# A change to a kernel

A Trainium2 kernel in raw Bass. Each change is traced through the code before it is run; then its result is given, and at the end why.

## The inputs

From the reference program:

~~~python
D_MODEL = 2048
BATCH = 1
SEQ = 512
DEPTH = 1
DEC_BATCH = 8
DEC_SEQ = 8
PAST_LEN = 2048
PAGE_SIZE = 128
A_WINDOWS = (128, 512, 2048)
A_DILATIONS = (1, 4, 16)
A_GROUPS = 3
A_HEADS = 8
A_HEAD_DIM = 128
A_WIDTH = A_HEADS * A_HEAD_DIM
A_QBLOCK = 128
ATT_SCALE = A_HEAD_DIM ** -0.5
SSM_D_INNER = D_MODEL
SSM_HEAD_DIM = 64
SSM_HEADS = SSM_D_INNER // SSM_HEAD_DIM
SSM_GROUPS = 8
SSM_D_STATE = 128
SSM_CONV_W = 4
SSM_CHUNK = 128
SSM_CONV_DIM = SSM_D_INNER + 2 * SSM_GROUPS * SSM_D_STATE
QKV_WIDTH = A_GROUPS * A_WIDTH
IN_SPLITS = (QKV_WIDTH, QKV_WIDTH, QKV_WIDTH, A_WIDTH, SSM_D_INNER, SSM_CONV_DIM, SSM_HEADS, D_MODEL, D_MODEL)
IN_WIDTH = sum(IN_SPLITS)
NORM_EPS = 1e-6
kernel_name = "hybrid_dilated_attn_ssd_step"
_drawn_inputs = setup_inputs
def setup_inputs(seed: int = 0) -> dict:
    key = jax.random.key(seed)
    ks = jax.random.split(key, 24)
    f32 = jnp.float32
    def nrm(k, shape, s):
        return jax.random.normal(k, shape, f32) * s
    wb = [min(w, PAST_LEN) for w in A_WINDOWS]
    kv_shape = lambda n: (DEPTH, DEC_BATCH, n, 2, A_HEADS, A_HEAD_DIM)
    dt0 = jnp.exp(jax.random.uniform(ks[15], (DEPTH, SSM_HEADS), f32, np.log(1e-3), np.log(1e-1)))
    return {
        "x_prompt": nrm(ks[0], (BATCH, SEQ, D_MODEL), 1.0),
        "x_sample": nrm(ks[1], (DEC_BATCH, DEC_SEQ, D_MODEL), 1.0),
        "cache_a_w128": nrm(ks[2], kv_shape(wb[0]), 1.0),
        "cache_a_w512": nrm(ks[3], kv_shape(wb[1]), 1.0),
        "cache_a_w2048": nrm(ks[4], kv_shape(wb[2]), 1.0),
        "state_conv": nrm(ks[5], (DEPTH, DEC_BATCH, SSM_CONV_W - 1, SSM_CONV_DIM), 1.0),
        "state_ssm": nrm(ks[6], (DEPTH, DEC_BATCH, SSM_HEADS, SSM_HEAD_DIM, SSM_D_STATE), 0.1),
        "c_prompt": nrm(ks[7], (BATCH, D_MODEL), 1.0),
        "c_sample": nrm(ks[8], (DEC_BATCH, D_MODEL), 1.0),
        "w_ada": nrm(ks[9], (DEPTH, D_MODEL, 3 * D_MODEL), 0.2 * D_MODEL ** -0.5),
        "b_ada": nrm(ks[10], (DEPTH, 3 * D_MODEL), 0.01),
        "g_pre": 1.0 + nrm(ks[11], (DEPTH, D_MODEL), 0.05),
        "g_post": 1.0 + nrm(ks[12], (DEPTH, D_MODEL), 0.05),
        "w_in": nrm(ks[13], (DEPTH, D_MODEL, IN_WIDTH), D_MODEL ** -0.5),
        "conv_w": nrm(ks[14], (DEPTH, SSM_CONV_W, SSM_CONV_DIM), SSM_CONV_W ** -0.5),
        "conv_b": nrm(ks[16], (DEPTH, SSM_CONV_DIM), 0.01),
        "dt_bias": dt0 + jnp.log(-jnp.expm1(-dt0)),
        "a_log": jnp.log(jax.random.uniform(ks[17], (DEPTH, SSM_HEADS), f32, 1.0, 16.0)),
        "d_skip": 1.0 + nrm(ks[18], (DEPTH, SSM_HEADS), 0.05),
        "g_ssm": 1.0 + nrm(ks[19], (DEPTH, SSM_D_INNER), 0.05),
        "w_o_a": nrm(ks[20], (DEPTH, A_WIDTH, D_MODEL), A_WIDTH ** -0.5),
        "w_o_b": nrm(ks[21], (DEPTH, SSM_D_INNER, D_MODEL), SSM_D_INNER ** -0.5),
        "w_o": nrm(ks[22], (DEPTH, D_MODEL, D_MODEL), D_MODEL ** -0.5),
    }
def setup_inputs(seed=0):
    import zlib
    import numpy as np
    out = dict(_drawn_inputs(seed))
    spreads = {}
    factors = {'g_post': 8.0, 'conv_b': 3.402, 'd_skip': 8.0, 'g_ssm': 8.0, 'w_o_a': 4.46}
    for name, (base, spread) in spreads.items():
        noise = np.random.default_rng([zlib.crc32(name.encode()), seed]).standard_normal(out[name].shape)
        drawn = base * np.exp(spread * noise) if base else spread * noise
        out[name] = __import__('jax').numpy.asarray(drawn.astype(out[name].dtype))
    for name, factor in factors.items():
        out[name] = (out[name] * factor).astype(out[name].dtype)
    return out
~~~

## The kernel

This version passes the check below. Parts that the changes do not touch are left out, as marked.

~~~python
from contextlib import ExitStack
import concourse.bass as bass
from concourse import mybir
F32 = mybir.dt.float32
F32R = mybir.dt.float32r
ACT = mybir.ActivationFunctionType
ALU = mybir.AluOpType
AX = mybir.AxisListType.X
ds = bass.ds
P = 128
D = 2048
KT = D // P
SEQ = 512
NB = 8
NT = 8
SAMP = NB * NT
TOK = SEQ + SAMP
NSEQ = 1 + NB
GROUPS = ((128, 1), (512, 4), (2048, 16))
H = 8
E = 128
AW = H * E
QKV = 3 * AW
# ... lines 24 to 26 left out
CONV = D + 2 * 8 * 128
COL_DT = COL_XBC + CONV
SH = 32
COL_R = COL_DT + SH
INW = COL_R + 2 * D
CW = 4
SG = 8
# ... lines 34 to 37 left out
SETS = [(2, c, (c,)) for c in range(8)] + [(1, c, (c, c + 4)) for c in range(4)] + [(0, 0, tuple(range(8)))]
# ... lines 39 to 69 left out
class Mem:
    def __init__(self, nc, ctx):
        self.nc, self.ctx = nc, ctx
        self.sems = []
# ... lines 74 to 77 left out
    def sem(self, name):
        if not self.sems:
            self.ctx.callback(self.nc.all_engine_barrier)
            self.ctx.callback(lambda: self.nc.clear_and_free_semaphores(self.sems))
        self.sems.append(self.nc.alloc_semaphore(name=name))
        return self.sems[-1]
    def prime(self, sems):
        engines = (self.nc.sync, self.nc.gpsimd, self.nc.scalar, self.nc.tensor, self.nc.vector)
        for i, sem in enumerate(sems):
            engines[i % len(engines)].sem_inc(sem, 1)
        self.nc.all_engine_barrier()
HEADS0 = 3 * H
BLOCK0 = HEADS0 + 7 * H + 31
UNITS = ([("q", g, h) for g in (2, 1, 0) for h in range(H)]
# ... lines 92 to 101 left out
NU = len(UNITS)
KINDS = [kind for kind, _, _ in UNITS]
# ... lines 104 to 116 left out
SLOT_OF = {entry: NADA + i if i >= INSIDE else EARLY[i] for i, entry in enumerate(STREAM)}
ENTRY = {s: entry for entry, s in SLOT_OF.items()}
ENTRY.update({s: ("a", n) for n, s in enumerate(ADA_SLOT)})
SLOT, BEFORE, LOADS = [], [], []
_next = [0, 0]
PSLOTS = 4
for _s in range(NADA + len(STREAM)):
# ... lines 124 to 135 left out
    SLOT.append(_slot)
    BEFORE.append(_before[-1] if _before else None)
    LOADS.append(len(_before) + 1)
SLOT_THIRD = min(_s for _s in range(SLOT_OF["u", BLOCK0], len(SLOT)) if SLOT[_s] == 2)
THIRD_LAST = max(_s for _s in range(SLOT_OF["u", BLOCK0]) if SLOT[_s] == 2)
def conv_tile(g, q):
    return (2 * g + q, 2 * g + q, 2 * SG + g, 3 * SG + g)[q]
def unit_cols(u):
    kind, g, n = UNITS[u]
    if kind in "qkv":
        return "qkv".index(kind) * QKV + g * AW + n * E, P
    if kind == "z":
        return COL_ZA + n * E, P
# ... lines 149 to 156 left out
    return n * P, P
STORED = [kind in "qkzrA" for kind in KINDS]
BY_CLASS = [kind in "qk" and g > 0 for kind, g, _ in UNITS]
STORES = [[sum(1 for v in range(u + 1) if v % 2 == c and STORED[v]) for u in range(NU)] for c in range(2)]
# ... lines 161 to 167 stand in the diff
DCHUNKS = [(s, c) for s in range(NSETS) for c in range(4)]
GRAINS = [(i, t) for i, (s, c) in enumerate(DCHUNKS) for t in SETS[s][2]]
FIRST = [min(n for n, (i, _) in enumerate(GRAINS) if i == j) for j in range(len(DCHUNKS))]
NGR = len(GRAINS)
NCH = len(DCHUNKS)
ATT0 = 61
PACE = 4
# ... lines 175 to 182 left out
SORDER = [(4, SEQ, SAMP)] + [(c, c * P, P) for c in range(4)]
# ... lines 184 to 188 left out
OG = 4
FIN = (0, 4, 1, 2, 3)
LAST_PAIR = [(NU - 2, 4), (NU - 2, 0), (NU - 2, 1), (NU - 1, 4), (NU - 1, 0), (NU - 1, 1), (NU - 2, 2), (NU - 1, 2), (NU - 2, 3), (NU - 1, 3)]
# ... lines 192 to 200 left out
def phase_all(nc, A, S):
    with ExitStack() as ctx:
        m = Mem(nc, ctx)
        ident, vec = m.sb("ident_sb", [P, P]), m.sb("vec", [P, 240])
        act = m.sb("act", [P, 2 * KT, TOK], F32R)
        raw = m.sb("w_raw", [P, 3, KT, P])
        wh = m.sb("w_hi", [P, 2, KT, P], F32R)
        wl = m.sb("w_lo", [P, 2, KT, P], F32R)
        ev = m.sb("ev", [P, 2, TOK])
# ... lines 210 to 218 left out
        ps_t, ps_w, ps_s = m.ps("ps_t"), m.ps("ps_w"), m.ps("ps_s", (P, 1024))
# ... lines 220 to 261 left out
        hF = ev
# ... lines 263 to 266 left out
        def slot(s):
            return fourth if SLOT[s] == 3 else raw[:, SLOT[s], :, :]
# ... lines 269 to 282 left out
        qk = side[:, 10208:13280].rearrange("p (x t) -> p x t", x=6)
        prow = side[:, 13280:13792]
        pT = side[:, 13792:14304].rearrange("p (x q) -> p x q", x=4)
        oU = side[:, 14304:15328].rearrange("p (s a e) -> p s a e", s=4, a=2)
        vP = side[:, 15328:16864].rearrange("p (x e) -> p x e", x=12)
# ... lines 288 to 293 stand in the diff
        Bt = side[:, 1280:1920].rearrange("p (c n) -> p c n", c=5)
        Bm = stacked[0:96, :].rearrange("p (a b n) -> p a b n", a=2, n=P)
        xds = side[96:P, 1920:2432].rearrange("p (a h q) -> p a h q", a=2, h=4)
        xds_high = stacked[96:P, 512:1024].rearrange("p (a h q) -> p a h q", a=2, h=4)
        dec2 = side[:, 2944:3968].rearrange("p (a h n) -> p a h n", a=2, h=4)
# ... lines 299 to 304 left out
        spare = raw[:, 2, :, :].rearrange("p k n -> p (k n)")
# ... lines 306 to 361 left out
        xT = ([raw[:, i, :, :].rearrange("p k n -> p (k n)") for i in range(3)]
# ... lines 363 to 365 left out
        o_stage, junk = ev[:, 0, 0:512], ev[:, 1, 0:512]
        o_banks = [ps_t[:, :], ps_w[:, :], Y, Z] + [acc[(O0 - 1) % 2][:, i, :] for i in range(2)]
# ... lines 368 to 370 left out
        def sems(*names):
            return [m.sem(n) for n in names]
        c_in, v_in, x_in, const_in = sems("c_in", "v_in", "x_in", "const_in")
        w_in, ra_in = sems("w_in0", "w_in1", "w_in2", "w_in3"), sems("ra_in0", "ra_in1", "ra_in2")
        c_act, c_t, v_t, set_up, pool_set = sems("c_act", "c_t", "v_t", "set_up", "pool_set")
        part_c, part_t = sems("part_c", "part_t")
        ada_used, sq_done, root_done, rstd_done, x_scaled = sems("ada_used", "sq_done", "root_done", "rstd_done", "x_scaled")
        mod_done, h_t, h_m, h_f, a_in, a_hi, a_lo = *sems("mod_done", "h_t", "h_m", "h_f"), sems("a_in0", "a_in1", "a_in2", "a_in3"), *sems("a_hi", "a_lo")
# ... lines 379 to 385 stand in the diff
        sm_m, sm_x, sm_e, sm_w = sems("sm_m", "sm_x", "sm_e", "sm_w")
        o_add, fold_t, zd_in, os_g, os_out = sems("o_add", "fold_t", "zd_in", "os_g", "os_out")
        qk_in, va_in, za_in, oa_out = sems("qk_in", "va_in", "za_in", "oa_out")
        at_sc, at_m, at_e, at_pt, at_c, at_o, at_t, at_g = sems("at_sc", "at_m", "at_e", "at_pt", "at_c", "at_o", "at_t", "at_g")
        ls_v = m.sem("ls_v")
        copied = m.sem("copied")
        dt_r, dt_d, dt_a, dt_t, dt_c, cs_out = sems("dt_r", "dt_d", "dt_a", "dt_t", "dt_c", "cs_out")
        st_in, ev_s, cv, xa_s = sems("st_in", "ev_s", "cv", "xa_s")
        sel_t, sel_c, conv_out, tt, xd, bt = sems("sel_t", "sel_c", "conv_out", "tt", "xd", "bt")
        csr_in, dd, d4, de, el, e4 = sems("csr_in0", "csr_in1"), *sems("dd", "d4", "de", "el", "e4")
        cb_t, cb_m, md, cs, xe, yt, stt, yd, sd = sems("cb_t", "cb_m", "md", "cs", "xe", "yt", "stt", "yd", "sd")
        hT_in, h0_in = sems("hT_in0", "hT_in1", "hT_in2"), sems("h0_in0", "h0_in1")
        bm, bd, xst_h, xst_l = sems("bm", "bd", "xst_h", "xst_l")
        sn_m, sn_t, sn_a, s_out = sems("sn_m", "sn_t", "sn_a", "s_out")
        st_t, st_c, p_out = sems("st_t", "st_c", "p_out")
        yz, ysq_d, ysum, ss_t, rt, yr, yn, y_out = sems("yz", "ysq_d", "ysum", "ss_t", "rt", "yr", "yn", "y_out")
        ma_d, mr_in, mr_d = m.sem("ma_d"), sems("mr_in0", "mr_in1"), m.sem("mr_d")
        rc = m.sem("rc")
        o_t, o_s, o_f, o_c, y_free, oa_free, fin_in, gg_d, f_sum, f_d, f_out = sems("o_t", "o_s", "o_f", "o_c", "y_free", "oa_free", "fin_in", "gg_d", "f_sum", "f_d", "f_out")
        xt_in = sems("xt_in0", "xt_in1", "xt_in2")
# ... lines 406 to 408 left out
        outp = [A["p_kv128"][0, 0], A["p_kv512"][0, 0], A["p_kv2048"][0, 0]]
        def step_of(half, offset):
            j = half - ATT0 - offset
            return (j // (4 * PACE), j % (4 * PACE) // PACE) if 0 <= j < 4 * H * PACE and j % PACE == 0 else None
        def head_of(half, offset):
            j = half - ATT0 - 3 * PACE - offset
            return j // (4 * PACE) if 0 <= j < 4 * H * PACE and j % (4 * PACE) == 0 else None
        def after(eng, sem, n):
            if n > 0:
                eng.wait_ge(sem, n)
        def free_bank(eng, u):
# ... lines 420 to 425 left out
            else:
                eng.wait_ge(evac, EVACS[u])
        @block.sync
        def _(sp):
            def slot_free(s):
# ... lines 431 to 434 left out
                if kind == "u":
                    sp.wait_ge(lo, 2 * n + 2)
# ... lines 437 to 443 left out
            def weights(u):
# ... lines 445 to 447 left out
                if kind == "t":
                    sp.dma_start(raw[:, SLOT[s], :, 0:SH], A["w_dt_t"].rearrange("p (k n) -> p k n", n=SH)).then_inc(w_in[SLOT[s]], 16)
                elif kind == "A":
                    sp.dma_start(slot[:, 0:KA * P], A["w_o_a_t"][n]).then_inc(w_in[SLOT[s]], 16)
                    sp.dma_start(slot[:, KA * P:KA * P + TOK], S["projT"][COL_R + n * P:COL_R + (n + 1) * P, :]).then_inc(ra_in[SLOT[s]], 16)
# ... lines 453 to 460 left out
            sp.dma_start(ident[:, :], A["ident"]).then_inc(c_in, 16)
            r = 0
            for name in ("b_ada", "g_pre", "g_ssm", "conv_b"):
                src = A[name].rearrange("a (r p) -> (a r) p", p=P)
                sp.dma_start(vrows[r:r + src.shape[0], :], src).then_inc(v_in, 16)
# ... lines 466 to 477 left out
            def gate_weights(n):
                s = SLOT_OF["g", n]
                slot_free(s)
                sp.dma_start(raw[:, SLOT[s], :, :].rearrange("p k n -> p (k n)"), A["w_gate_t"][n]).then_inc(w_in[SLOT[s]], 16)
            def query_rows(gi, a):
                for half in range(2):
                    sp.dma_start(qd[half * 64:half * 64 + 64, a, :, :].rearrange("p t e -> p (t e)"),
                                 S["rows"][0, :, gi].rearrange("p t e -> p (t e)")).then_inc(q_in[a], 16)
# ... lines 486 to 490 left out
            def new_rows(w, a, sem):
                for half in range(2):
                    sp.dma_start(kd[half * 64:half * 64 + 64, a, 0:1536].rearrange("p (g t e) -> p g t e", g=3, e=E),
                                 S["rows"][w, :, :, 4 * half:4 * half + 4, :]).then_inc(sem, 16)
            def new_queries(gi, a):
                for half in range(2):
                    sp.dma_start(qn[half * 64:half * 64 + 64, a, :, :].rearrange("p t e -> p (t e)"),
                                 S["rows"][0, :, gi].rearrange("p t e -> p (t e)")).then_inc(nq_in, 16)
# ... lines 499 to 503 left out
            def decode_loads(half):
# ... lines 505 to 529 left out
                if half == NEWS0 - 1:
                    sp.wait_ge(d_mul, 2 * NGR)
                    sp.wait_ge(smp_out, LAST_OUT[HEADS0 + 7 * H - 2])
# ... lines 533 to 548 left out
                if half == FOLD0 - 2:
                    sp.dma_start(zd.rearrange("p (h t) -> p h t", h=H),
                                 S["projT"][COL_ZA:COL_ZA + AW, SEQ:TOK].rearrange("(h e) t -> e h t", h=H)).then_inc(zd_in, 16)
                if half == FOLD0 + 2:
                    sp.wait_ge(os_g, 1)
                    sp.dma_start(S["oaT"][:, SEQ:TOK].rearrange("(h e) t -> e h t", h=H),
                                 oS.rearrange("p (h t) -> p h t", h=H)).then_inc(os_out, 16)
            def attention_loads(half):
                j = half - ATT0
                for h in range(H):
                    if j == 4 * PACE * h - 4:
                        last = HEADS0 + 7 * h + 2
                        sp.wait_ge(stored[0], 16 * STORES[0][last])
                        sp.wait_ge(stored[1], 16 * STORES[1][last])
# ... lines 563 to 569 stand in the diff
                        for gi in range(3):
                            rows = S["kvtok"][:, gi * AW + h * E:gi * AW + (h + 1) * E]
                            order = "(x p) n -> p x n" if gi == 0 else "(p x) n -> p x n"
                            sp.dma_start(vP[:, 4 * gi:4 * gi + 4, :], rows.rearrange(order, x=4)).then_inc(va_in, 16)
                    if j == 4 * PACE * h + 8:
                        last = HEADS0 + 7 * h + 6
# ... lines 576 to 578 left out
                        sp.dma_start(za, S["projT"][COL_ZA + h * E:COL_ZA + (h + 1) * E, 0:SEQ]).then_inc(za_in, 16)
            def dt_loads(half):
# ... lines 581 to 590 left out
                if half == 2 * BLOCK0 + 8:
                    sp.wait_ge(dt_d, 5)
                    sp.dma_start(S["csT"], csv).then_inc(cs_out, 16)
# ... lines 594 to 598 left out
            def log_decays(g, i):
                _, t0, n = SORDER[i]
                after(sp, d4, 7 * g + (0, 0, 3, 4, 5)[i])
                after(sp, el, 4 * g + (0, 0, 1, 1, 2)[i])
                sp.dma_start(csr2[:, i % 2, :, 0:n], S["csT"][4 * g:4 * g + 4, t0:t0 + n].unsqueeze(0).to_broadcast((P, 4, n))).then_inc(csr_in[i % 2], 16)
# ... lines 604 to 609 stand in the diff
                older = [(gg, kk) for gg in range(g + 1) for kk in range(4) if (gg, kk) < (g, k) and hT_buf(gg, kk) == hT_buf(g, k)]
                if older:
                    sp.wait_ge(yt, 5 * older[-1][0] + older[-1][1] + 1)
                spare_free(g, hT_buf(g, k))
# ... lines 614 to 621 left out
            def ssm_loads(g, o):
# ... lines 623 to 625 left out
                if o in (1, 3, 6, 8, 10):
                    log_decays(g, (1, 3, 6, 8, 10).index(o))
                if o == 3:
                    sp.wait_ge(sel_c, g + 1)
                    for dst, rows in ((A["p_conv"][0].rearrange("b k c -> (b k) c"), slice(0, 3)),
                                      (A["s_conv"][0].rearrange("b k c -> (b k) c"), slice(3, 27))):
                        for q, n in ((0, 2), (2, 1), (3, 1)):
                            c0 = conv_tile(g, q) * P
                            sp.dma_start(dst[:, c0:c0 + n * P], selr[rows, q * P:(q + n) * P]).then_inc(conv_out, 16)
# ... lines 635 to 648 left out
                if o == 21:
                    sp.wait_ge(yn, 2 * g + 2)
                    sp.dma_start(S["ynT"][2 * g * P:(2 * g + 2) * P, :].rearrange("(j p) t -> p j t", p=P), ysq).then_inc(y_out, 16)
            def y_rows(k):
                sp.wait_ge(y_out, 16 * (k // 2 + 1))
                sp.wait_ge(a_in[k % 4], 16 * (k // 4 + 2))
                sp.dma_start(y_raw(k), S["ynT"][k * P:(k + 1) * P, :]).then_inc(a_in[k % 4], 16)
            def attended_rows():
                sp.wait_ge(used, A0)
                for k in range(4, KA):
                    sp.wait_ge(a_in[k % 4], 16)
                    sp.dma_start(oL[:, k, :].bitcast(F32), S["oaT"][k * P:(k + 1) * P, :]).then_inc(a_in[k % 4], 16)
            def out_loads(half):
                if half == 2 * A0 - 4:
# ... lines 663 to 665 left out
                    for k in range(4):
                        sp.dma_start(xa2[:, 0, k, :], S["oaT"][k * P:(k + 1) * P, :]).then_inc(a_in[k], 16)
# ... lines 668 to 677 left out
                for n in range(KT):
                    if half == 2 * (B0 + n) - 1:
# ... lines 680 to 683 left out
                        sp.dma_start(mix[:, n, :], S["maT"][n * P:(n + 1) * P, :]).then_inc(mr_in[n % 2], 16)
                        sp.dma_start(rbs[:, n % KA, :], S["projT"][COL_R + D + n * P:COL_R + D + (n + 1) * P, :]).then_inc(mr_in[n % 2], 16)
                if half == 2 * O0 + 4:
# ... lines 687 to 689 left out
                    sp.dma_start(gateP, S["gate"][0:1, :].to_broadcast((P, D))).then_inc(fin_in, 16)
                    for b in range(NB):
                        sp.dma_start(gateS[b * NT:(b + 1) * NT, :], S["gate"][b + 1:b + 2, :].to_broadcast((NT, D))).then_inc(fin_in, 16)
# ... lines 693 to 733 left out
            for part in range(2):
                cols = slice(part * D // 2, (part + 1) * D // 2)
# ... lines 736 to 742 left out
        def _(pool):
# ... lines 744 to 746 left out
            def copy(gi, row, n, b):
                src = cache[gi][b:b + 1, NT + row:NT + row + n, :, :, :].rearrange("b s k h e -> (b s k h e)")
                dst = newbuf[gi][b:b + 1, row:row + n, :, :, :].rearrange("b s k h e -> (b s k h e)")
                pool.dma_start(dst.rearrange("(q x) -> q x", q=16), src.rearrange("(q x) -> q x", q=16)).then_inc(copied, 16)
            def ssm(g, o):
# ... lines 752 to 759 left out
                if o in (6, 12):
# ... lines 761 to 763 left out
                    for hh in range(2):
                        rows = slice(64 * hh, 64 * hh + 64)
# ... lines 766 to 769 left out
            def weights_low(u):
                cols = unit_cols(u)[1]
# ... lines 772 to 774 left out
                for part in range(2):
                    ks = slice(part * kt // 2, (part + 1) * kt // 2)
                    pool.wait_ge(hi, 2 * u + 1 + part)
                    dst = wh[:, u % 2, ks, SH:2 * SH] if KINDS[u] == "t" else wl[:, u % 2, ks, 0:cols]
                    nc.gpsimd.tensor_tensor(dst, raw[:, SLOT[s], ks, 0:cols],
                                            wh[:, u % 2, ks, 0:cols].bitcast(F32), ALU.subtract).then_inc(lo, 1)
            sent = 0
            weights_low(0)
            for u in range(NU):
# ... lines 784 to 789 left out
                for half in (2 * u, 2 * u + 1):
                    for g, o in ssm_steps(half):
                        if o in (4, 6, 12):
                            pool.wait_ge(lo, 2 * min(u + 2, NU))
# ... lines 794 to 797 left out
        def _(act_e):
# ... lines 799 to 818 left out
            for t in (3, 4):
                n = P if t < 4 else SAMP
                nc.scalar.activation(x[0:n, t, :], x[0:n, t, :], ACT.Copy, scale=rstd[0:n, t:t + 1]).then_inc(x_scaled, 1)
            def split_h(k):
                act_e.wait_ge(h_f, k + 1)
                nc.scalar.activation(hH[:, k, :], hF[:, k % 2, :], ACT.Copy).then_inc(a_hi, 1)
            def high(u):
                s, cols, kt = SLOT_OF["u", u], unit_cols(u)[1], depth(u)
                act_e.wait_ge(w_in[SLOT[s]], 16 * (LOADS[s]))
                if u >= 2:
                    act_e.wait_ge(used, u - 1)
                for part in range(2):
                    ks = slice(part * kt // 2, (part + 1) * kt // 2)
                    nc.scalar.activation(wh[:, u % 2, ks, 0:cols], raw[:, SLOT[s], ks, 0:cols], ACT.Copy).then_inc(hi, 1)
# ... lines 833 to 849 stand in the diff
                act_e.wait_ge(smp_t, n + 1)
                if n:
                    act_e.wait_ge(smp_out, LAST_OUT[u - 1])
                nc.scalar.activation(tokst[0:SAMP, 4, :], ps_t[0:SAMP, 0:E], ACT.Copy).then_inc(smp_c, 1)
                act_e.wait_ge(smp_c, n + 1)
                act_e.dma_start(S["rows"][w].rearrange("(b h) g t e -> h g b t e", h=H)[h, gi], tokst[0:SAMP, 4, :]).then_inc(smp_out, 16)
                if kind != "q":
                    win = GROUPS[gi][0]
                    act_e.dma_start(newbuf[gi][:, win - NT:win, w - 1, h, :], tokst[0:SAMP, 4, :]).then_inc(smp_out, 16)
            def ev_free(u):
                v = u - 2
                while v >= 0 and KINDS[v] in "stB":
                    v -= 2
                if v < 0:
                    return
# ... lines 865 to 870 stand in the diff
                elif kind == "O":
                    act_e.wait_ge(o_t, n + 1)
            def store_unit(u):
                c, (col, cols) = u % 2, unit_cols(u)
                kind, g, n = UNITS[u]
                act_e.wait_ge(used, u + 1)
                banks = acc[c][0:cols, :, 0:HALF]
                if kind == "s":
# ... lines 879 to 882 left out
                    nc.scalar.activation(zs[:, n, :].rearrange("p (a n) -> p a n", a=2), banks, ACT.Silu).then_inc(evac, 1)
                    return
                if kind == "t":
                    act_e.wait_ge(at_sc, 4 * H)
                    nc.scalar.activation(dt_raw.rearrange("p (a n) -> p a n", a=2), banks, ACT.Copy).then_inc(evac, 1)
                    act_e.wait_ge(n_mul, 6)
                    nc.scalar.activation(dt_rest.rearrange("p (a n) -> p a n", a=2), acc[c][SH:2 * SH, :, 0:HALF], ACT.Copy).then_inc(dt_r, 1)
                    return
                ev_free(u)
                func = {"z": ACT.Silu, "r": ACT.Sigmoid}.get(kind, ACT.Copy)
                if BY_CLASS[u]:
                    rows = ev[:, c, 0:SEQ].rearrange("p (r i) -> p r i", r=4)
                    for part, (i0, i1) in enumerate(((0, HALF // 4), (HALF // 4, P))):
                        nc.scalar.activation(rows[:, :, i0:i1], acc[c][:, part, 0:4 * (i1 - i0)].rearrange("p (i r) -> p r i", r=4), ACT.Copy)
                    nc.scalar.activation(ev[:, c, SEQ:TOK], acc[c][:, 1, SEQ - HALF:HALF], ACT.Copy).then_inc(evac, 1)
                else:
                    nc.scalar.activation(ev[0:cols, c, :].rearrange("p (a n) -> p a n", a=2), banks, func).then_inc(evac, 1)
                if STORED[u]:
                    act_e.wait_ge(evac, EVACS[u])
                    t = SEQ if kind in "qk" else TOK
                    act_e.dma_start(S["projT"][col:col + cols, 0:t], ev[0:cols, c, 0:t]).then_inc(stored[c], 16)
            def store_a(n):
                u = A0 + n
                act_e.wait_ge(ma_d, n + 1)
                act_e.dma_start(S["maT"][n * P:(n + 1) * P, :], ev[:, u % 2, :]).then_inc(stored[u % 2], 16)
            def attention(half):
# ... lines 909 to 911 left out
                if at := step_of(half, 0):
                    h, r = at
                    act_e.wait_ge(at_m, 5 * (4 * h + r) + 5)
                    for a in range(2):
                        cols = slice(P if a == 0 and r == 0 else 256 * a, 256 * (a + 1))
# ... lines 917 to 919 left out
                if at := step_of(half, 2):
# ... lines 921 to 924 left out
                    lo = 0 if r else 1
                    nc.scalar.activation(pT[:, lo:4, :], ps_s[:, lo * P:4 * P].rearrange("p (x q) -> p x q", q=P), ACT.Copy).then_inc(at_c, 1)
                if at := step_of(half, 4):
# ... lines 928 to 930 left out
                    nc.scalar.activation(oU[:, r, :, :], ps_w[:, 0:2 * P].rearrange("p (a e) -> p a e", a=2), ACT.Copy).then_inc(at_c, 1)
                if (h := head_of(half, 9)) is not None:
                    act_e.wait_ge(at_g, h + 1)
                    act_e.dma_start(S["oaT"][h * E:(h + 1) * E, 0:SEQ], za).then_inc(oa_out, 16)
# ... lines 935 to 957 left out
            def ssm(g, o):
# ... lines 959 to 1004 left out
                if o == 17:
                    act_e.wait_ge(st_t, g + 1)
                    nc.scalar.activation(Sout, Y[:, 0:2 * P].rearrange("p (j n) -> p j n", j=2), ACT.Copy).then_inc(st_c, 1)
# ... lines 1008 to 1016 left out
                if o == 20:
                    act_e.wait_ge(yr, 2 * g + 2)
                    for j in range(2):
                        nc.scalar.activation(ysq[:, j, :], yT[:, j, :], ACT.Copy, scale=vec[:, 64 + 2 * g + j:65 + 2 * g + j]).then_inc(yn, 1)
            def split_oa():
                act_e.wait_ge(used, A0)
                for k in range(KA):
# ... lines 1024 to 1026 left out
                    src = xa2[:, 0, k, :] if k < 4 else oL[:, k, :].bitcast(F32)
                    nc.scalar.activation(oH[:, k, :], src, ACT.Copy).then_inc(a_hi, 1)
            def split_y(k):
# ... lines 1030 to 1034 left out
                nc.scalar.activation(y_high(k), y_raw(k), ACT.Copy).then_inc(a_hi, 1)
            def split_m(n):
# ... lines 1037 to 1041 left out
                nc.scalar.activation(m_high(n), mix[:, n, :], ACT.Copy).then_inc(a_hi, 1)
            def sample_out(g):
                act_e.wait_ge(o_t, 4 * g + 1)
                after(act_e, o_f, g)
                nc.scalar.activation(o_stage, s_banks[g % 2], ACT.Copy).then_inc(o_s, 1)
# ... lines 1047 to 1052 left out
            def last_square(t):
                i, n = FIN.index(t), P if t < 4 else SAMP
# ... lines 1055 to 1060 left out
                if k == 0:
                    high(0)
                if k == LAG - 2:
                    high(1)
                split_h(k)
# ... lines 1066 to 1073 stand in the diff
                    for n in range(KA):
                        split_m(n)
                if u == O0:
                    high(O0 + 1)
                    for n in range(KA, KT):
# ... lines 1079 to 1090 left out
                if KINDS[u] not in "ABO":
# ... lines 1092 to 1097 left out
                elif group >= 0:
                    sample_out(group)
                    squares(group, 0)
                    squares(group, 1)
                if u + 2 < NU and u + 1 not in (A0, O0):
# ... lines 1103 to 1108 stand in the diff
                for g, o in ssm_steps(2 * u + 1):
                    ssm(g, o)
                if 0 <= group < OG - 1:
                    for t in (2, 3, 4):
                        squares(group, t)
            act_e.wait_ge(tok_out, HEAD_OUT[NU - 1])
            act_e.wait_ge(smp_out, LAST_OUT[NU - 1])
        @block.tensor
        def _(pe):
            pe.wait_ge(c_act, 1)
            for k in range(KT):
                mm = nc.tensor.transpose(ps_t[:, k * NSEQ:(k + 1) * NSEQ], cact[:, k * P:(k + 1) * P], ident[0:NSEQ, 0:NSEQ])
            mm.then_inc(c_t, 1)
            pe.wait_ge(set_up, 2)
            def vectors():
                pe.wait_ge(v_in, 80)
                nc.tensor.transpose(ps_w[:, 0:112], vrows, ident[0:112, 0:112])
                nc.tensor.transpose(ps_w[:, 128:256], cwrows, ident[:, :]).then_inc(v_t, 1)
            def partial_sums(src, n):
                for k in range(KT):
                    q = 32 * (k % 4)
                    mm = nc.tensor.matmul(ps_s[q:q + 32, (n % 2) * 512:(n % 2) * 512 + P], c32[:, k, :], slot(src)[:, k, :],
                                          start=(k < 4), stop=(k >= KT - 4))
                mm.then_inc(ada_used, 1)
            def both_halves(u, k):
                c, cols, last = u % 2, unit_cols(u)[1], depth(u) - 1
                if u < INSIDE and k == 0:
                    pe.wait_ge(lo, 2 * u + 2)
                pe.wait_ge(a_lo, FIRST_LOW.get(u, 0) + k + 1)
                for part in range(2):
                    out = acc[c][0:cols, part, 0:HALF]
                    high, low = operand(u, k, slice(part * HALF, (part + 1) * HALF))
                    nc.tensor.matmul(out, wh[:, c, k, 0:cols], high, start=(k == 0), stop=False)
                    nc.tensor.matmul(out, wh[:, c, k, 0:cols], low, start=False, stop=False)
                    mm = nc.tensor.matmul(out, wl[:, c, k, 0:cols], high, start=False, stop=(k == last))
# ... lines 1144 to 1204 left out
            def both_limbs(u, half):
                c = u % 2
                out = acc[c][0:2 * SH, half, 0:HALF]
                if half == 0:
                    pe.wait_ge(lo, 2 * u + 2)
# ... lines 1210 to 1214 left out
            def multiply(u, half):
                c, cols, kt = u % 2, unit_cols(u)[1], depth(u)
# ... lines 1217 to 1219 left out
                if half == 0:
                    pe.wait_ge(lo, 2 * u + (2 if u in FIRST_LOW or u == O0 - 1 else 1))
# ... lines 1222 to 1233 left out
                out = acc[c][0:cols, half, 0:HALF]
                if KINDS[u] == "t":
# ... lines 1236 to 1239 left out
                for k in range(kt):
                    if half == 0 and 2 * k == kt:
                        pe.wait_ge(lo, 2 * u + 2)
                    high, low = operand(u, k, slice(half * HALF, (half + 1) * HALF))
                    nc.tensor.matmul(out, wh[:, c, k, 0:cols], high, start=(k == 0), stop=False)
                    nc.tensor.matmul(out, wh[:, c, k, 0:cols], low, start=False, stop=False)
                    mm = nc.tensor.matmul(out, wl[:, c, k, 0:cols], high, start=False, stop=(k == kt - 1))
                    if u == B0 - 1 and half == 1 and k < kt - 1:
# ... lines 1248 to 1266 stand in the diff
                    if h == 0:
                        pe.wait_ge(const_in, 96)
                    pe.wait_ge(ls_v, 11 * h + 2)
                    nc.tensor.matmul(turned[:, 0:32], to_token, spread[:, 32:64], start=True, stop=True)
                    nc.tensor.matmul(turned[:, 32:64], to_class, spread[:, 0:32], start=True, stop=True).then_inc(at_t, 1)
                if (h := head_of(half, 8)) is not None:
                    pe.wait_ge(ls_v, 11 * h + 11)
                    for s in range(4):
                        nc.tensor.matmul(turned[:, s * P:(s + 1) * P], oU[:, s, 0, :], ident[:, :], start=(s == 0), stop=False)
                    for r in range(4):
                        mm = nc.tensor.matmul(turned[:, r:SEQ:4], oU[:, r, 1, :], ident[:, :], start=False, stop=(r == 3))
                    mm.then_inc(at_t, 1)
                if at := step_of(half, 0):
                    h, r = at
                    n = 4 * h + r
                    cls, first = slice(r * P, (r + 1) * P), max(0, r - 1) * P
# ... lines 1283 to 1285 left out
                    nc.tensor.matmul(ps_s[:, 2 * P - (r + 1) * P + first:2 * P], qk[:, 0, cls], qk[:, 3, first:(r + 1) * P], start=True, stop=True)
# ... lines 1287 to 1289 left out
                if at := step_of(half, 2):
                    h, r = at
                    pe.wait_ge(at_e, 5 * h + r + 1)
                    for y in range(0 if r else 1, 4):
                        mm = nc.tensor.transpose(ps_s[:, y * P:(y + 1) * P], prow[:, y * P:(y + 1) * P], ident[:, :])
# ... lines 1295 to 1320 left out
            def columns_of(g, i):
                xa = xa2[:, g % 2]
                _, t0, n = SORDER[i]
# ... lines 1324 to 1332 left out
            def products(g, i):
                xa = xa2[:, g % 2]
                _, t0, n = SORDER[i]
# ... lines 1336 to 1341 left out
            def outputs(g, i):
                xa, dec = xa2[:, g % 2], dec2[:, i % 2]
                _, t0, n = SORDER[i]
# ... lines 1345 to 1442 left out
            def out_steps(u, half):
                g, quad = (u - O0) // 4, (u - O0) % 4
                pe.wait_ge(lo, 2 * u + 1 + half)
# ... lines 1446 to 1475 left out
            def last_tile(u, t):
                g, quad = OG - 1, (u - O0) % 4
                for kk in range(4):
# ... lines 1479 to 1481 left out
                    if t == 4:
                        pe.wait_ge(lo, 2 * u + 1 + kk // 2)
                        nc.tensor.matmul(s_banks[g % 2], m_sample(k), whk, start=False, stop=False)
                        mm = nc.tensor.matmul(s_banks[g % 2], m_sample(k), wlk, start=False, stop=(k == KT - 1))
                    else:
                        out, tok = o_bank(g, t), slice(t * P, (t + 1) * P)
# ... lines 1488 to 1494 left out
            def last_pair():
                for u, t in LAST_PAIR:
                    last_tile(u, t)
                    if u == NU - 1 and t == 0:
                        fold_samples(OG - 1)
            for u in range(NU):
                if u == NU - 2:
                    last_pair()
                if u >= NU - 2:
# ... lines 1504 to 1511 stand in the diff
                for g, o in ssm_steps(2 * u):
                    ssm(g, o)
                if u >= INSIDE:
                    multiply(u, 1)
                if u and u - 1 in LAST_ROWS:
# ... lines 1517 to 1522 left out
                if u == FOLD0 // 2:
                    pe.wait_ge(smp_c, len(LAST_ROWS))
# ... lines 1525 to 1528 left out
        def _(dve):
# ... lines 1530 to 1534 left out
            nc.vector.tensor_copy(c32[:, :, 0:NSEQ], ps_t[:, 0:KT * NSEQ].rearrange("p (k s) -> p k s", s=NSEQ)).then_inc(set_up, 1)
            TT(pick, ident[:, 0:NSEQ], ident[:, 32:32 + NSEQ], ALU.add).then_inc(set_up, 1)
            for q in (2, 3):
                dve.wait_ge(set_up, q + 1)
                TT(pick, pick, ident[:, 32 * q:32 * q + NSEQ], ALU.add).then_inc(set_up, 1)
            TT(fold[:, :], ident[:, 0:SAMP], ident[:, SAMP:P], ALU.add).then_inc(set_up, 1)
# ... lines 1541 to 1551 left out
            def modulate(n):
                k = n // 2
                dve.wait_ge(part_t, n + 1)
                src = ada_sums(n)
                if n % 2 == 0:
                    TS(mod[:, k, 0:NSEQ], src, vec[:, k:k + 1], None, ALU.add).then_inc(mod_done, 1)
                else:
                    TS(mod[:, k, NSEQ:2 * NSEQ], src, b1[:, k:k + 1], vec[:, 48 + k:49 + k], ALU.add, ALU.mult).then_inc(mod_done, 1)
# ... lines 1560 to 1603 left out
            def gate(g):
                cols = slice(512 * g, 512 * g + 512)
# ... lines 1606 to 1609 left out
            def key_grain(n):
                j, t = GRAINS[n]
                (s, c), first = DCHUNKS[j], FIRST[j] == n
                gi = SETS[s][0]
# ... lines 1614 to 1637 left out
            def value_grain(n):
                j, t = GRAINS[n]
                (s, c), first = DCHUNKS[j], FIRST[j] == n
                gi = SETS[s][0]
# ... lines 1642 to 1728 left out
            def attention(half):
# ... lines 1730 to 1765 left out
                if at := step_of(half, 0):
                    h, r = at
                    n = 4 * h + r
                    own, lo = stats(h)[:, 0], 0 if r else P
# ... lines 1770 to 1834 left out
            def decays(g, i):
                c, t0, n = SORDER[i]
# ... lines 1837 to 1851 left out
            def weighted(g, i):
                xa, dec, de4 = xa2[:, g % 2], dec2[:, i % 2], de42[:, i % 2]
                _, t0, n = SORDER[i]
# ... lines 1855 to 1869 left out
            def sample_inputs(g):
# ... lines 1871 to 1873 left out
                for a in range(2):
                    rows = slice(32 * a, 32 * a + 32)
# ... lines 1876 to 1889 left out
            def finished(g, i):
                xa = xa2[:, g % 2]
                _, t0, n = SORDER[i]
# ... lines 1893 to 1916 left out
            def ssm(g, o):
# ... lines 1918 to 1941 left out
                if o == 16:
                    for j in range(2):
                        for hh in range(2):
                            rows = slice(64 * hh, 64 * hh + 64)
# ... lines 1946 to 1950 left out
                if o == 17:
                    dve.wait_ge(yz, 6 * g + 5)
                    dve.wait_ge(yd, 10 * g + 10)
                    dve.wait_ge(evac, EVACS[UNIT["s", g, 1]])
# ... lines 1955 to 1963 left out
            def gate_a(n):
# ... lines 1965 to 1968 left out
                dve.wait_ge(ra_in[SLOT[s]], 16 * sum(1 for v in range(A0, u + 1) if SLOT[SLOT_OF["u", v]] == SLOT[s]))
# ... lines 1970 to 1973 left out
            def gate_b(n):
# ... lines 1975 to 1985 left out
                TT(mix[:, n, :], mix[:, n, :], ev[:, c, :], ALU.add).then_inc(mr_d, 1)
            def low_m(n):
                dve.wait_ge(a_hi, SPLIT_M + n + 1)
                high = m_high(n).bitcast(F32)
                TT(m_sample(n)[:, SAMP:2 * SAMP], mix[:, n, SEQ:TOK], high[:, SEQ:TOK], ALU.subtract).then_inc(a_lo, 1)
                TT(m_low(n), mix[:, n, 0:SEQ], high[:, 0:SEQ], ALU.subtract).then_inc(a_lo, 1)
            def low_oa(k):
                dve.wait_ge(a_hi, SPLIT_OA + k + 1)
                src = xa2[:, 0, k, :] if k < 4 else oL[:, k, :].bitcast(F32)
                TT(oL[:, k, :], src, oH[:, k, :].bitcast(F32), ALU.subtract).then_inc(a_lo, 1)
# ... lines 1996 to 1999 left out
            def gated_out(g):
                cols = slice(512 * g, 512 * g + 512)
                dve.wait_ge(gg_d, 2)
                for t in range(4):
# ... lines 2004 to 2007 left out
                    TT(outP[:, t, cols], o_bank(g, t), gateP[:, cols], ALU.mult).then_inc(o_c, 1)
                dve.wait_ge(o_f, g + 1)
                TT(outs[4][0:SAMP, cols], o_bank(g, 4), gateS[0:SAMP, cols], ALU.mult).then_inc(o_c, 1)
            def gated_last(t):
                g, cols = OG - 1, slice(512 * (OG - 1), 512 * OG)
                if t == 4:
                    dve.wait_ge(o_f, g + 1)
                    TT(outs[4][0:SAMP, cols], o_bank(g, 4), gateS[0:SAMP, cols], ALU.mult).then_inc(o_c, 1)
# ... lines 2016 to 2018 left out
                else:
                    dve.wait_ge(used, NU)
                TT(outP[:, t, cols], o_bank(g, t), gateP[:, cols], ALU.mult).then_inc(o_c, 1)
            def mean_square(t):
                n = P if t < 4 else SAMP
                dve.wait_ge(sq_done, 5 + 5 * (OG - 1) + FIN.index(t) + 1)
                TR(fstat[0:n, t, 0:1], fsum[0:n, t, :], AX, ALU.add).then_inc(f_sum, 1)
            def inverse_root(t):
                n = P if t < 4 else SAMP
                dve.wait_ge(root_done, 3 + FIN.index(t))
                nc.vector.reciprocal(fstat[0:n, t, 2:3], fstat[0:n, t, 1:2]).then_inc(rstd_done, 1)
            def residual(t):
                i = FIN.index(t)
# ... lines 2032 to 2037 left out
                dve.wait_ge(c_in, 80)
                if t == 4:
                    STT(outs[4][0:SAMP, :], outs[4][0:SAMP, :], fstat[0:SAMP, 4, 2:3], xT[4][0:SAMP, :], ALU.mult, ALU.add).then_inc(f_d, 1)
                    return
# ... lines 2042 to 2047 stand in the diff
            for half in range(2 * NU):
                u = half // 2
                if half % 2 == 0 and u:
                    if KINDS[u - 1] == "A":
                        gate_a(u - 1 - A0)
                    if KINDS[u - 1] == "B":
# ... lines 2054 to 2061 left out
                for n in grains.get(half - KEYS0, ()):
                    key_grain(n)
                softmax(half)
                for n in grains.get(half - VALS0, ()):
# ... lines 2066 to 2075 left out
                if half % 2 and KINDS[u - 1] == "x":
# ... lines 2077 to 2079 left out
                        ssm(g, o)
                if half % 2:
                    for k in range(KA):
                        if u == A0 + 2 + k:
                            low_y(k)
# ... lines 2085 to 2090 stand in the diff
                if half == 2 * O0:
                    for n in range(KA, KT):
                        low_m(n)
                if half == 2 * O0 + 2:
                    dve.wait_ge(a_lo, SPLIT_M + 2 * KT)
# ... lines 2096 to 2100 left out
                if u >= O0 and (u - O0) % 4 == 3 and half % 2 and u < NU - 1:
# ... lines 2102 to 2131 left out
def build(nc, A):
    S = {"gate": nc.dram_tensor("gate", (NSEQ, D), F32).ap(),
         "projT": nc.dram_tensor("projT", (INW, TOK), F32).ap(),
         "csT": nc.dram_tensor("csT", (SH, TOK), F32).ap(),
         "ynT": nc.dram_tensor("ynT", (D, TOK), F32).ap(),
         "maT": nc.dram_tensor("maT", (D, TOK), F32).ap(),
         "oaT": nc.dram_tensor("oaT", (AW, TOK), F32).ap(),
         "kvtok": nc.dram_tensor("kvtok", (SEQ, QKV), F32).ap(),
         "rows": nc.dram_tensor("rows", (3, NB * H, 3, NT, E), F32).ap()}
    phase_all(nc, A, S)
def layouts(inputs):
# ... lines 2143 to 2155 left out
    for s, (gi, cls, _) in enumerate(SETS):
        d = GROUPS[gi][1]
        rows = caches[gi][:, cls:cls + (P - 1) * d + 1:d]
# ... lines 2159 to 2165 left out
    order = [[conv_tile(g, q) for q in range(4)] for g in range(SG)]
    rows = inputs["state_conv"][0].reshape(NB, CW - 1, CONV // P, P)[:, :, order]
# ... lines 2168 to 2171 left out
def kernel(**inputs):
# ... lines 2173 to 2183 left out
    for name, a in arrays.items():
        A[name[3:]] = nc.dram_tensor(name, a.shape, mybir.dt.from_np(a.dtype), kind="ExternalInput").ap()
    for name, shape in OUTS:
        A[name] = nc.dram_tensor(f"out_{name}", shape, F32, kind="ExternalOutput").ap()
# ... lines 2188 to 2190 left out
~~~

## The check

Each version is built for the chip and then run in the instruction-level simulator with its race detector on. The run must end, and the outputs must be finite and agree with the reference within bounds. A version can fail by a data race, a semaphore race, a deadlock, NaN or inf, wrong values, a read of memory that it has not written, or a refusal by the build. The simulator fills memory that was never written with NaN and refuses most reads of bytes that still belong to an earlier tile.

## Change 1, to the kernel above

~~~diff
--- before.py
+++ after.py
@@ -161,7 +161,7 @@
 EVACS = [sum(1 for v in range(u + 1) if KINDS[v] not in "ABO") for u in range(NU)]
 HEAD_ROWS = [u for u, kind in enumerate(KINDS) if kind in "kv"]
 LAST_ROWS = [u for u, kind in enumerate(KINDS) if kind in "qkv"]
-HEAD_DMAS = [{"k": 1, "v": 2}.get(kind, 0) for kind in KINDS]
+HEAD_DMAS = [{"k": 4, "v": 8}.get(kind, 0) for kind in KINDS]
 LAST_DMAS = [{"q": 1, "k": 2, "v": 2}.get(kind, 0) for kind in KINDS]
 HEAD_OUT = [16 * sum(HEAD_DMAS[:u + 1]) for u in range(NU)]
 LAST_OUT = [16 * sum(LAST_DMAS[:u + 1]) for u in range(NU)]
@@ -288,6 +288,7 @@
         za = side[:, 16864:17376]
         mprompt = side[:, 17376:17760]
         tokst = side[:, 17764:18404].rearrange("p (t e) -> p t e", t=5)
+        blocks = raw[:, 2, 0:8, :].rearrange("p (a k) n -> p a (k n)", a=2)
         zd = side[:, 8704:9216]
         oS = side[:, 9216:9728]
         xdt = side[:, 0:1280].rearrange("p (c h q) -> p c h q", c=5, h=4)
@@ -379,7 +380,7 @@
         gate_d, gate_out = sems("gate_d", "gate_out")
         hi, lo, used, evac = sems("hi_done", "lo_done", "mm_done", "evac_done")
         stored = sems("stored0", "stored1")
-        tok_t, tok_c, tok_out = sems("tok_t", "tok_c", "tok_out")
+        tok_b, tok_out = sems("tok_b", "tok_out")
         smp_t, smp_c, smp_out = sems("smp_t", "smp_c", "smp_out")
         q_in, d_in, n_in, nq_in = sems("q_in0", "q_in1"), sems("d_in0", "d_in1"), *sems("n_in", "nq_in")
         d_mul, d_sum, n_mul, n_sum = sems("d_mul", "d_sum", "n_mul", "n_sum")
@@ -563,7 +564,7 @@
                         if h:
                             sp.wait_ge(at_sc, 4 * h)
                         sp.dma_start(qk, S["projT"][0:2 * QKV, 0:SEQ].rearrange("(x h e) t -> h e x t", x=6, h=H)[h]).then_inc(qk_in, 16)
-                    if j == 4 * PACE * h:
+                    if j == 4 * PACE * h + 2:
                         sp.wait_ge(tok_out, HEAD_OUT[HEADS0 + 7 * h + 5])
                         if h:
                             sp.wait_ge(at_o, 4 * h)
@@ -604,6 +605,7 @@
             def spare_free(g, i):
                 if g == 0 and i:
                     sp.wait_ge(lo, 2 * ENTRY[THIRD_LAST][1] + 2)
+                    sp.wait_ge(tok_out, HEAD_OUT[NU - 1])
                 if g == SG - 1 and i:
                     sp.wait_ge(a_lo, SPLIT_OA + 4)
             def carried(g, k):
@@ -833,17 +835,16 @@
             def store_rows(u):
                 kind, gi, h = UNITS[u]
                 n = HEAD_ROWS.index(u)
-                act_e.wait_ge(tok_t, n + 1)
-                if n:
-                    act_e.wait_ge(tok_out, HEAD_OUT[u - 1])
-                nc.scalar.activation(tokst[:, 0:4, :], ps_t[:, :].rearrange("p (t e) -> p t e", e=E), ACT.Copy).then_inc(tok_c, 1)
-                act_e.wait_ge(tok_c, n + 1)
-                t0 = 3 if gi == 0 else 0
-                order = "(p t) e -> p t e" if BY_CLASS[u] else "(t p) e -> p t e"
-                act_e.dma_start(outp[gi][:, "qkv".index(kind) - 1, h, :].rearrange(order, p=P), tokst[:, t0:4, :]).then_inc(tok_out, 16)
+                act_e.wait_ge(tok_b, n + 1)
+                first = 12 if gi == 0 else 0
+                outputs = [(outp[gi][:, "qkv".index(kind) - 1, h, :], first)]
                 if kind == "v":
-                    cols = slice(gi * AW + h * E, gi * AW + (h + 1) * E)
-                    act_e.dma_start(S["kvtok"][:, cols].rearrange("(t p) e -> p t e", p=P), tokst[:, 0:4, :]).then_inc(tok_out, 16)
+                    outputs.append((S["kvtok"][:, gi * AW + h * E:gi * AW + (h + 1) * E], 0))
+                for dst, b0 in outputs:
+                    for a in range(4):
+                        rows = slice(32 * a, 32 * a + 32)
+                        act_e.dma_start(dst[:, rows].rearrange("(b j) e -> j b e", j=32),
+                                        blocks[rows, n % 2, 32 * b0:SEQ].rearrange("p (b e) -> p b e", e=32)).then_inc(tok_out, 16)
             def store_samples(u):
                 kind, gi, h = UNITS[u]
                 n, w = LAST_ROWS.index(u), "qkv".index(kind)
@@ -865,6 +866,8 @@
                 kind, g, n = UNITS[v]
                 if STORED[v]:
                     act_e.wait_ge(stored[v % 2], 16 * STORES[v % 2][v])
+                if v in HEAD_ROWS:
+                    act_e.wait_ge(tok_b, HEAD_ROWS.index(v) + 1)
                 elif kind == "x":
                     act_e.wait_ge(cv, 8 * (4 * g + n + 1))
                     act_e.wait_ge(ev_s, 4 * (4 * g + n + 1))
@@ -1066,8 +1069,6 @@
             for u in range(NU):
                 if u == A0:
                     split_oa()
-                if u and u - 1 in HEAD_ROWS:
-                    store_rows(u - 1)
                 if KINDS[u - 1] == "A":
                     store_a(u - 1 - A0)
                 if u == O0 - 1:
@@ -1103,6 +1104,8 @@
                     high(u + 2)
                 if u and u - 1 in LAST_ROWS:
                     store_samples(u - 1)
+                if u and u - 1 in HEAD_ROWS:
+                    store_rows(u - 1)
                 attention(2 * u + 1)
                 softmax(2 * u + 1)
                 dt_part(2 * u + 1)
@@ -1248,19 +1251,10 @@
                         mm.then_inc(oa_free, 1)
                 if half == 1:
                     mm.then_inc(used, 1)
-            def token_rows(u):
-                n = HEAD_ROWS.index(u)
-                pe.wait_ge(evac, EVACS[u])
-                pe.wait_ge(smp_c, sum(1 for v in LAST_ROWS if v < u))
-                for t in range(4):
-                    mm = nc.tensor.transpose(ps_t[:, t * P:(t + 1) * P], ev[:, u % 2, t * P:(t + 1) * P], ident[:, :])
-                mm.then_inc(tok_t, 1)
             def sample_rows(u):
                 pe.wait_ge(evac, EVACS[u])
                 if u:
                     pe.wait_ge(smp_c, sum(1 for v in LAST_ROWS if v < u))
-                if u in HEAD_ROWS:
-                    pe.wait_ge(tok_c, HEAD_ROWS.index(u) + 1)
                 nc.tensor.transpose(ps_t[0:SAMP, 0:P], ev[:, u % 2, SEQ:TOK], ident[:, :]).then_inc(smp_t, 1)
             def attention(half):
                 if (h := head_of(half, 4)) is not None:
@@ -1504,8 +1498,6 @@
                     continue
                 if u >= INSIDE:
                     multiply(u, 0)
-                if u and u - 1 in HEAD_ROWS:
-                    token_rows(u - 1)
                 attention(2 * u)
                 if INSIDE < u <= INSIDE + NGATE and (u - INSIDE) % 4 == 0:
                     gate_rows((u - INSIDE) // 4 - 1)
@@ -2042,6 +2034,17 @@
                 for piece in range(2):
                     cols = slice(piece * D // 2, (piece + 1) * D // 2)
                     STT(outs[3][:, cols], outs[3][:, cols], fstat[:, 3, 2:3], xT[3][:, cols], ALU.mult, ALU.add).then_inc(f_d, 1)
+            def turn_rows(u):
+                n = HEAD_ROWS.index(u)
+                dve.wait_ge(evac, EVACS[u])
+                if n == 0:
+                    dve.wait_ge(lo, 2 * ENTRY[THIRD_LAST][1] + 2)
+                if n >= 2:
+                    dve.wait_ge(tok_out, HEAD_OUT[HEAD_ROWS[n - 2]])
+                src = ev[:, u % 2, 0:SEQ]
+                if BY_CLASS[u]:
+                    src = src.rearrange("p (r i) -> p i r", r=4)
+                nc.vector.transpose(blocks[:, n % 2, :], src).then_inc(tok_b, 1)
             grains = {}
             for n in range(NGR):
                 grains.setdefault(grain_half(n), []).append(n)
@@ -2085,6 +2088,8 @@
                 if half == 2 * B0 - 1:
                     for k in range(KA, KT):
                         low_y(k)
+                if half % 2 and u and u - 1 in HEAD_ROWS:
+                    turn_rows(u - 1)
                 if half == 2 * O0 - 2:
                     for n in range(KA):
                         low_m(n)
~~~

### Trace

1. Hunks, in order.
 - `HEAD_DMAS` goes from 1/2 to 4/8 per k/v unit, so `HEAD_OUT` (targets of `tok_out`) grows.
 - `blocks` is a new view of `raw[:, 2, 0:8, :]`, two buffers of 512 fp32 per partition.
 - Semaphores `tok_t`, `tok_c` are replaced by `tok_b`.
 - The `vP` load moves from j = 16h to 16h + 2.
 - `spare_free` gains a wait on `tok_out`.
 - `store_rows` (ACT) drops the copy through `tokst[:, 0:4]`; it issues 4 or 8 DMAs from `blocks`.
 - `ev_free` gains `tok_b` for v in `HEAD_ROWS`.
 - `store_rows` moves to after `store_samples`.
 - PE `token_rows` and the `tok_c` wait in `sample_rows` go away.
 - DVE gains `turn_rows`, called in odd halves.

2. Counts. HEADS0 = 24, and each head takes 7 units; k sits at offsets 0 to 2 and v at 3 to 5, consistent with `last = HEADS0 + 7 * h + 2` and `tok_out, HEAD_OUT[HEADS0 + 7 * h + 5]`. A k unit issues one output times 4 quadrants = 4 DMAs; a v unit issues two times 4 = 8. That matches the constants. HEAD_OUT is 64 after unit 24, 128 after 25, 192 after 26, 320 after 27, and 16·(24·4 + 24·8) = 4608 at the end. Counts close.

3. Does the block transpose with the DMA give the right rows? The Trainium skill, on the Vector engine, says its transpose works on independent 32×32 blocks, SBUF to SBUF. For partition block a and column block b, `blocks[32a+j, 32b+i] = src[32a+i, 32b+j]`, with token 32b+j and feature 32a+i. The DMA reads `blocks[rows, n % 2, ...]` as (j, b, e) and writes `dst[:, rows]` as `(b j) e -> j b e`: token 32b+j, feature 32a+e. Correct. For group 0, `first = 12` begins at column 384, leaving 128 tokens, as tile 3 did before.

4. By-class units. `store_unit` writes `rows[:, r, i]` from token 4i+r. `src.rearrange("p (r i) -> p i r", r=4)` streams element 4i+r, so token order returns. Source and destination both hold 512 elements; the source is 3-D. Whether the builder accepts that pair of shapes is not printed. Both operands are fp32 in SBUF, from partition 0.

5. Does ACT overwrite `ev` while DVE reads it? For unit u, `ev_free` looks at v = u-2. The `if STORED[v]` and new `if v in HEAD_ROWS` are separate; x and O are neither stored nor head rows, so their `elif` branches still run. The wait `tok_b >= HEAD_ROWS.index(v) + 1` covers the transpose. A v unit, not stored, used to be covered by ACT's own copy chain and now is covered by this. The sample columns remain covered by `smp_t` in `store_samples`. This closes.

6. Does `ps_t` lose an order? `token_rows` and the ACT copy that read its result leave together. Remaining per-unit use is `sample_rows`, which waits for all earlier `smp_c`. `tokst[:, 4, :]` is still guarded by `smp_out`. No printed waiter of `tok_t` or `tok_c` is left. Closes.

7. Slot 2 as `blocks`. `turn_rows` with n = 0 waits `lo >= 2*ENTRY[THIRD_LAST][1] + 2`, and THIRD_LAST is the last slot-2 stream entry before BLOCK0 = 24+56+31 = 111. If that entry is a unit well after 26, DVE waits at half 51 for work that lies behind it, and everything stops; if it lies early, the wait is easy. The slot assignment (lines 124 to 135) is left out, so this is not decided. The later owner, `spare`, waits `tok_out` to its final 4608; that side closes.

8. Buffer reuse in `blocks`: head rows 24, 25, 26 are n = 0, 1, 2, so n = 2 overwrites buffer 0. The guard is `if n >= 2: dve.wait_ge(tok_out, HEAD_OUT[HEAD_ROWS[n - 2]])`, i.e. `tok_out >= 64`. Which DMAs can have incremented `tok_out` by then?
 - DVE at half 51 transposes unit 24, tok_b = 1; ACT at u = 25 issues 4 DMAs (n = 0).
 - DVE at half 53 transposes unit 25 into buffer 1, with no `tok_out` wait as n = 1; tok_b = 2.
 - ACT at u = 26 waits `tok_b >= 2` and issues 4 more DMAs (n = 1) on the same `tok_out`.
 - DVE at half 55 waits `tok_out >= 64`.
Is there any wait that holds the n = 1 DMAs until n = 0 has landed? The old line `act_e.wait_ge(tok_out, HEAD_OUT[u - 1])` did that; the change removes it and puts nothing in its place. `tok_b` says only that the transposes are done.

9. Could queue order save the count, since all eight DMAs are issued from ACT? The Trainium skill, in "DMA: Bandwidth & Descriptors", says that completion is not FIFO per issuing engine, that a DMA's engines finish independently and each adds 1, and that two DMAs in flight sharing one semaphore can let a wait for the first pass on the second's increments; it asks for one semaphore per in-flight slot. Here 64 can be made of, say, 60 increments of n = 0 and 4 of n = 1. The wait passes while four engines still read buffer 0, and the transpose of unit 26 writes over it.

10. A middle trip repeats it: unit 33 (head 1, last k) is n = 8, and waits for HEAD_OUT of n = 6, unit 31, while the 4 DMAs of unit 32 (n = 7) may be in flight. The last, n = 47, waits for n = 45 beside n = 46. The SP wait for `vP` has the same weakness: for head 3 at half 111 (unit 55), HEAD_OUT of unit 50 is awaited while rows of units 52 or 53 may already be counting. Before the change only one unit's DMAs were ever in flight on `tok_out`, so both kinds of count were exact.

11. Later `vP` load: j = 16h + 2 for h = 0 is half 63, after the store of unit 29 at ACT u = 30. `ssm` and final ACT waits on 4608 take the full total, so they are exact.

12. Weighing. The certain fault on the printed lines is the shared `tok_out`: intermediate totals awaited with two units' DMAs in flight, first at n = 2. It is a wait that different increments can meet; the overwrite of `blocks` is its consequence. The wait of step 7 would come earlier, as a deadlock, only if slot 2 still streams weights past the first head units, and that rests on lines left out. The forecast is a semaphore race on `tok_out`.

Verdict before the run: it fails with a semaphore race (chance of passing: 6 in 100).

### Result

The version failed with a semaphore race.

~~~text
SemaphoreRace: DVE (I-29214) waits for semaphore $142 tok_out >= 64, which can be met by Activation (I-3286) (incremented it to 16), Activation (I-3287) (incremented it to 32), Activation (I-3288) (incremented it to 48), Activation (I-3289) (incremented it to 64) and also by Activation (I-3309) (incremented it to 80), Activation (I-3310) (incremented it to 96), Activation (I-3311) (incremented it to 112), Activation (I-3312) (incremented it to 128): on hardware the wait may pass after either.
~~~

## Trying a fix

Step 8 names it: on `tok_out`, I-3286 to I-3289 (unit 24) supply the 64, and I-3309 to I-3312 (unit 25) can supply it too. Restoring only the dropped ACT wait also mends step 10's `vP` wait, and both halves of `blocks` stay in use.

~~~diff
--- before.py
+++ after.py
@@ -837,4 +837,6 @@
                 n = HEAD_ROWS.index(u)
                 act_e.wait_ge(tok_b, n + 1)
+                if n:
+                    act_e.wait_ge(tok_out, HEAD_OUT[u - 1])
                 first = 12 if gi == 0 else 0
                 outputs = [(outp[gi][:, "qkv".index(kind) - 1, h, :], first)]
~~~

Each unit's DMAs now follow the full count of all earlier head rows, so no later increment can replace one that DVE or SP counts. `HEAD_OUT[u - 1]` holds 64 at unit 25 and never includes unit u itself. The new wait is on DMAs issued before it, so it adds no cycle. The left-out slot assignment, other users of slot 2 and the by-class transpose shape may still hide a second fault. Chance of passing: 80 in 100.

The patched version passed the check.

The passing run bears out the cause; it was on the simulator, not on a chip. It does not single out the SP wait for `vP`, which the same line covers. The patch cures the fault but adds more order than `blocks` needs: DVE may still transpose the next unit, yet that unit's DMAs wait for all earlier ones, so the overlap of two units' output DMAs is given up. The rest of the change stays.

## Why change 1 failed

The message's rule decides it, and the Trainium skill's page "DMA: Bandwidth & Descriptors" gives the reason: each engine adds its own 1, so two DMAs in flight on one semaphore can fill each other's count. An increment that a wait does not count is safe when it is ordered after the wait, or after the increments that the wait does count. Unit 25's increments were ordered after neither. The first kernel had the second order from `act_e.wait_ge(tok_out, HEAD_OUT[u - 1])`.

A chip would be harmed as well (not run): the transpose could overwrite buffer 0 while unit 24's DMAs still read it.

The trace in hindsight. The forecast was right. Steps 8 and 9 decided it and hold. Recounted: 64, 128, 192 and 320 after units 24 to 27, 4608 at the end; n = 6 is unit 31, and BLOCK0 is 111.

Step 7 rested on left-out slot lines and left a deadlock open. The patched version keeps that `lo` wait and ends, so that doubt is closed, as is step 4's doubt about the transpose operand's shape. Step 10's second fault, the SP wait for `vP`, is not named by the message; its mechanism follows from the code, and the restored wait removes it too.

To carry over. When a change drops a wait that kept one unit's DMAs in flight and double-buffers their source, recheck every intermediate total awaited on their shared semaphore; either keep that wait, or give each buffer its own semaphore, as the DMA page asks per in-flight slot.
